# A change to a kernel

A Trainium2 kernel in raw Bass. Each change is traced through the code before it is run; then its result is given, and at the end why.

## The inputs

From the reference program:

~~~python
D_MODEL = 1024
BATCH = 1
SEQ = 256
DEPTH = 1
DEC_BATCH = 8
DEC_SEQ = 1
PAST_LEN = 2048
PAGE_SIZE = 128
RET_HEADS = 8
RET_DV = D_MODEL // RET_HEADS
RET_DK = RET_DV
RET_WIDTH = RET_HEADS * RET_DV
RET_CHUNK = 128
ROPE_BASE = 10000.0
RET_GN_EPS = 1e-5
RWKV_HEAD = 64
RWKV_HEADS = D_MODEL // RWKV_HEAD
RWKV_WIDTH = RWKV_HEADS * RWKV_HEAD
LORA_DECAY = max(32, int(round(D_MODEL ** 0.5 * 1.8 / 32)) * 32)
LORA_A = max(32, int(round(D_MODEL ** 0.5 * 1.8 / 32)) * 32)
LORA_G = max(32, int(round(D_MODEL ** 0.8 * 0.6 / 32)) * 32)
RWKV_GN_EPS = 64e-5
OFF_Q = 0
OFF_K = OFF_Q + RET_HEADS * RET_DK
OFF_V = OFF_K + RET_HEADS * RET_DK
OFF_GSW = OFF_V + RET_WIDTH
OFF_SHIFT = OFF_GSW + RET_WIDTH
N_SHIFT = 3 * RWKV_WIDTH + LORA_DECAY + LORA_A + LORA_G
OFF_GATE_A = OFF_SHIFT + N_SHIFT
OFF_GATE_B = OFF_GATE_A + D_MODEL
N_IN = OFF_GATE_B + D_MODEL
N_GROUPS = 4
EXPERTS_PER_GROUP = 8
N_EXPERTS = N_GROUPS * EXPERTS_PER_GROUP
TOP_K = 2
D_EXPERT = 256
~~~

The reference program's inputs, by name, type and shape:

~~~text
x_prompt: float32 [1, 256, 1024]
x_sample: float32 [8, 1, 1024]
state_ret: float32 [1, 8, 8, 128, 128]
state_rwkv: float32 [1, 8, 16, 64, 64]
state_shift: float32 [1, 8, 1024]
norm_mix: float32 [1, 1024]
w_in: float32 [1, 1024, 9504]
mu_shift: float32 [1, 3360]
ret_gn_w: float32 [1, 1024]
rwkv_w0: float32 [1, 1024]
rwkv_w2: float32 [1, 64, 1024]
rwkv_a0: float32 [1, 1024]
rwkv_a2: float32 [1, 64, 1024]
rwkv_g2: float32 [1, 160, 1024]
rwkv_k_k: float32 [1, 1024]
rwkv_k_a: float32 [1, 1024]
rwkv_r_k: float32 [1, 16, 64]
rwkv_lnx_w: float32 [1, 1024]
rwkv_lnx_b: float32 [1, 1024]
w_out: float32 [1, 1024, 1024]
norm_ffn: float32 [1, 1024]
router_group_w: float32 [1, 1024, 4]
router_group_b: float32 [1, 4]
router_expert_w: float32 [1, 1024, 32]
router_expert_b: float32 [1, 32]
expert_w_gate: float32 [1, 32, 1024, 256]
expert_w_up: float32 [1, 32, 1024, 256]
expert_w_down: float32 [1, 32, 256, 1024]
norm_final: float32 [1024]
~~~

## The kernel

This version passes the check below. Parts that the changes do not touch are left out, as marked.

~~~python
from contextlib import ExitStack
import numpy as np
import concourse.bass as bass
from concourse import mybir
ALU = mybir.AluOpType
ACT = mybir.ActivationFunctionType
F32 = mybir.dt.float32
F32R = mybir.dt.float32r
I32 = mybir.dt.int32
AX_X = mybir.AxisListType.X
P = 128
D = 1024
KT = D // P
TP = 256
TT = TP // P
B = 8
T = TP + B
# ... lines 18 to 20 left out
HD = 64
C = 64
NCH = TP // C
PAST = 2048
NG, EPG = 4, 8
NE = NG * EPG
DE = 256
CAP = 32
QE = 4
# ... lines 30 to 32 left out
RING = 19
STAGES = 3 * NQ
PIECES = QE * STAGES
EARLY = 10
# ... lines 37 to 53 left out
LOGW_C = -0.5 * float(np.exp(-0.5))
# ... lines 55 to 63 left out
    scale = P ** -0.5
# ... lines 65 to 74 left out
        for tt in range(TT):
# ... lines 76 to 144 left out
        self.top = nc.sbuf_top
        self.ring = nc.alloc_sbuf_tensor_at("ring", [P, RING * PIECE], F32, offset=nc.sbuf_top - 4 * RING * PIECE)
    def place(self, j):
        at = RING - 1 - j % RING
# ... lines 149 to 154 left out
def hybrid_moe_step(nc, a, o, k):
    w_in = a["w_in"][0].rearrange("(k p) c -> p k c", p=P)
    with ExitStack() as top:
        keep = {}
        def alloc(ctx, table, name, shape, dt=F32, side=None):
            table[name] = ctx.enter_context(nc.sbuf_tensor(name, shape, dt, side=side))
            return table[name]
        sem = Semaphores(nc)
        banks = top.enter_context(nc.psum_tensor("banks", [P, 8, 512], F32))
        psum = [banks[:, n] for n in range(8)]
        keep["banks"] = banks
        cst = {}
        for n in ("ident", "tri", "ones", "slot"):
            alloc(top, cst, "c_" + n, list(k[n].shape))
        x = alloc(top, keep, "x", [P, 3, D])
        xn = alloc(top, keep, "xn", [P, 3, D])
# ... lines 171 to 176 stand in the diff
        for n, handle in enumerate(early):
            sem.named[f"early{n}"] = handle
        moe_phase(nc, a, o, k, alloc, sem, psum, cst, keep, pieces)
        sem.next_phase()
def mixer_phase(nc, a, o, k, w_in, alloc, sem, psum, cst, keep, pieces, early):
    with ExitStack() as ctx:
        sb = {}
        def buf(name, shape):
            return alloc(ctx, sb, name, shape)
# ... lines 186 to 189 left out
        ident, one64, mean64, mean128 = (cst["c_" + n] for n in ("ident", "one64", "mean64", "mean128"))
        eps = keep["eps"]
        gbc = buf("gbc", [P, D])
        NROW = 5
        merged = buf("merged", [P, KT, T])
        sv, vsm = buf("sv", [P, P // B, B]), buf("vsm", [P, B])
        svt = buf("svt", [NROW * B, P])
        vbc = buf("vbc", [P, NROW, B, HD])
        st, prod = buf("st", [P, B, HD]), buf("prod", [P, B, HD])
        sa = buf("sa", [P, B])
        sy, syc, sysq, syr = (buf(nm, [P, KT, B]) for nm in ("sy", "syc", "sysq", "syr"))
# ... lines 201 to 211 left out
        wall = buf("wall", [P, KT, KT * P])
# ... lines 213 to 215 left out
        pr = xroom[:, 0:16 * C].rearrange("p (u n c) -> p u n c", u=4, n=4)
        la = xroom[:, 16 * C:24 * C].rearrange("p (u n c) -> p u n c", u=4, n=2)
        nroom = keep["xn"][:].rearrange("p t d -> p (t d)")
        at2w, at4w = (nroom[:, n * 8 * C:(n + 1) * 8 * C].rearrange("p (u n c) -> p u n c", u=4, n=2) for n in range(2))
# ... lines 220 to 237 left out
        stat = alloc(pro, sb, "stat", [P, 3, 4])
# ... lines 239 to 241 left out
        mult, add, sub = ALU.mult, ALU.add, ALU.subtract
        def mm(pe, out, lhsT, rhs, start, stop, loose=False):
            return nc.tensor.matmul(out, lhsT, rhs, start=start, stop=stop, skip_group_check=loose)
# ... lines 245 to 378 left out
        ygate, ybias = buf("ygate", [P, TP]), buf("ybias", [P, TP])
        mshift = [front_buf(f"mshift{n}", [P, TX + 1]) for n in range(3)]
        r, kx, vx = front_tok("r"), front_tok("kx"), tok("vx")
        thw, tha, gg = front_tok("thw"), front_tok("tha"), front_tok("gg")
# ... lines 383 to 393 left out
        a2, a4, nt, nn = (buf(nm, [P, 4, C]) for nm in ("a2", "a4", "nt", "nn"))
# ... lines 395 to 400 left out
        ycg, yt = buf("ycg", [P, TP]), buf("yt", [P, TP])
# ... lines 402 to 404 left out
        zst = [buf(f"zst{n}", [P, HD]) for n in range(NCH)]
        zout = buf("zout", [HD, 2, HD])
        ys, yc, ysq, yrs = tok("ys"), tok("yc"), tok("ysq"), tok("yrs")
# ... lines 408 to 413 left out
        os_ = ys
        osq, ors, oc = tok("osq"), tok("ors"), tok("oc")
        pj = [psum[0], psum[1]]
        M = psum[2:8]
# ... lines 418 to 421 left out
        def c4(x):
            return x[:, 0:4 * C].rearrange("p (u c) -> p u c", u=4)
        def beside(b, width, at=0, step=None):
            step = step or width
            return lambda ps, u: banks[ps, 2 + b + u % 2, u // 2 * step + at:u // 2 * step + at + width]
        def heads(b, width):
            return banks[:, 2 + b:4 + b, 0:2 * width].rearrange("p h (t c) -> p t h c", t=TT)
        def by_heads(x):
            return x.rearrange("p (t h) c -> p t h c", h=2)
# ... lines 431 to 442 left out
        def done(eng, name, i):
            eng.wait_ge(sem(name), i + 1)
        def past(eng, name, n):
            eng.wait_ge(sem(name), n)
# ... lines 447 to 476 left out
        def pe_pass(pe, i, n, wst):
            front, back = i is not None, n is not None
            late = back and not (isinstance(n, int) and n == 1)
            def meanwhile(kk_):
                if not front:
                    if kk_ == 0:
                        pe.wait_ge(sem("ga_tanh"), KT)
# ... lines 484 to 491 stand in the diff
                project(pe, i, U_RK, 1)
# ... lines 493 to 495 left out
            if back:
# ... lines 497 to 503 left out
                for t in range(TT):
                    for m, src in ((0, bt), (2, kt)):
                        for par in range(2):
                            at = slice(t * P + par * C, t * P + par * C + C)
# ... lines 508 to 510 left out
                for t in range(TT):
                    for par in range(2):
                        at = slice(t * P + par * C, t * P + par * C + C)
# ... lines 514 to 519 stand in the diff
                project(pe, i, U_R, 0)
                project(pe, i, U_R, 1)
            if back:
# ... lines 523 to 530 left out
                by_chunk(pe, lambda ps, u: c4(M[4])[ps, u, :], lambda ps, u: pr[ps, u, 2, :],
                         lambda ps, u: tmk[ps, u // 2, 2, HALF[u % 2]]).then_inc(sem("inverse_mm"), 1)
            if front:
# ... lines 534 to 557 stand in the diff
                mm(pe, pj[1][:, 0:T], one64[:], kks[:], True, True).then_inc(sem("projected"), 1)
                project(pe, i, U_Q, 0)
            if back:
# ... lines 561 to 563 left out
                by_chunk(pe, lambda ps, u: c4(M[0])[ps, u, :], lambda ps, u: a8i[ps, u, :], lambda ps, u: w2s[ps, u, :]).then_inc(sem("inverse_mm"), 1)
                past(pe, "rhs_ready", n)
                past(pe, "o_sq", n)
                mm(pe, M[4][:, 0:T], mean128[:], osq[:], True, True).then_inc(sem("ovar_mm"), 1)
# ... lines 568 to 574 stand in the diff
# ... lines 575 to 579 left out
                if late:
                    settle(pe)
# ... lines 582 to 588 stand in the diff
# ... lines 589 to 593 left out
# ... lines 594 to 600 stand in the diff
                settle(pe)
# ... lines 602 to 608 stand in the diff
# ... lines 609 to 644 left out
            for c in range(1, NCH):
                if back:
# ... lines 647 to 657 left out
                    for h in range(2):
                        hs = slice(HD * h, HD * h + HD)
# ... lines 660 to 671 stand in the diff
            if front:
# ... lines 673 to 680 left out
                nc.tensor.transpose(M[0][:, 0:P], krx[:].rearrange("p j r -> p (j r)"), ident[:])
# ... lines 682 to 689 stand in the diff
# ... lines 690 to 708 left out
                mm(pe, M[0][:, 0:T], mean128[:], os_[:], True, True).then_inc(sem("omean_mm"), 1)
        wst = {n: front_buf("wst_" + n, [P, P]) for n in ("w", "a", "ga", "gb")}
        def act_pass(act, i, n):
# ... lines 712 to 714 left out
            def y_root(m, bank):
                past(act, "yvar_mm", m)
                A.activation(yrs[:, 0:TP], bank[:, 0:TP], ACT.Sqrt, bias=eps[:, 1:2]).then_inc(sem("y_root"), 1)
# ... lines 718 to 772 left out
            if front:
# ... lines 774 to 779 left out
                A.activation(thg[:], pj[1][:, 0:T], ACT.Tanh, scale=0.5).then_inc(sem("gs_tanh"), 1)
            if back:
                past(act, "y_mm", n)
                for par in range(2):
                    last = A.copy(ys[:, 0:TP].rearrange("p (t a c) -> p t a c", t=TT, a=2)[:, :, par, :],
                                  YB[par][:, 0:TT * C].rearrange("p (t c) -> p t c", t=TT))
# ... lines 786 to 792 stand in the diff
                done(act, "kv8_mm", i)
                A.copy(ks8[:], M[0][:, 0:2 * P].rearrange("p (n c) -> p n c", n=2)).then_inc(sem("ks8_ready"), 1)
            if back:
                past(act, "yc_ready", n)
                A.activation(ysq[:, 0:TP], yc[:, 0:TP], ACT.Square).then_inc(sem("y_sq"), 1)
            if front:
# ... lines 799 to 805 stand in the diff
                A.copy(stp[:], M[4][:, 0:P]).then_inc(sem("stp_ready"), 1)
                done(act, "o_mm", i)
                A.copy(os_[:], M[5][:, 0:T]).then_inc(sem("o_copy"), 1)
                done(act, "svt_mm", i)
                last_pass(act, "scr_sent", 16 * i)
                A.copy(svt[:], M[1][0:NROW * B, 0:P]).then_inc(sem("svt_ready"), 1)
                projected(act, i, U_GB)
# ... lines 813 to 846 stand in the diff
                dve.wait_ge(sem("row_prod"), 2 * n + (at - 2))
# ... lines 848 to 850 left out
            def self_wait(name):
                done(dve, name, i)
# ... lines 853 to 878 left out
            if back:
# ... lines 880 to 885 left out
                for h in range(2):
                    last = V.tensor_tensor(la[:, h::2, :, :], M[2 + h][:, 0:TT * C].rearrange("p (t c) -> p t c", t=TT).unsqueeze(2).broadcast_to([P, TT, 2, C]),
# ... lines 888 to 912 stand in the diff
                V.tensor_tensor(kmod[:], kmod[:], kx[:], mult).then_inc(sem("kmod_ready"), 1)
                self_wait("lp_ready")
                V.tensor_tensor(lpx[:], lp[:], thw[:], sub).then_inc(sem("lpx_ready"), 1)
            if front:
                mix(2, "v", vx, U_RV)
            if back:
                inverse(dve, "a8", n)
                V.tensor_tensor(by_heads(a8i), heads(4, C), eye2, add).then_inc(sem("a8i_ready"), 1)
# ... lines 921 to 924 left out
            if back:
# ... lines 926 to 931 stand in the diff
                dve.wait_ge(sem("kk_step"), i * 3 + 1)
                V.reciprocal(kkn[:], kkn[:]).then_inc(sem("kk_step"), 1)
            if back:
                inverse(dve, "nt", n)
                V.tensor_copy(by_heads(nt[:]), heads(2, C)).then_inc(sem("nt_copy"), 1)
# ... lines 937 to 942 stand in the diff
                inverse(dve, "n2", n)
# ... lines 944 to 949 stand in the diff
# ... lines 950 to 973 left out
            for c in range(NCH):
# ... lines 975 to 979 left out
                if front:
# ... lines 981 to 987 left out
                    elif c == 2:
# ... lines 989 to 1000 stand in the diff
            if front:
# ... lines 1002 to 1005 left out
                V.tensor_tensor(vdiag[:], ks8[:, 1:2, :].broadcast_to([P, 2, P]), pair[:].unsqueeze(2).broadcast_to([P, 2, P]), mult).then_inc(sem("vdiag_ready"), 1)
# ... lines 1007 to 1022 left out
            if back:
# ... lines 1024 to 1038 stand in the diff
                self_wait("gates_ready")
# ... lines 1040 to 1047 stand in the diff
                V.scalar_tensor_tensor(out=ybias[:], in0=bonus[:, 0:TP], scalar=par("lnx_b"), in1=gg[:, 0:TP], op0=add, op1=mult)
                V.tensor_copy(spost[:, 0, bass.ds(i, 1), :].rearrange("p o b -> p (o b)"), bonus[:, TP:T])
                V.tensor_copy(spost[:, 1, bass.ds(i, 1), :].rearrange("p o b -> p (o b)"), gg[:, TP:T]).then_inc(sem("front_end"), 1)
# ... lines 1051 to 1082 left out
            def then(ins):
                count[0] += 1
                ins.then_inc(sem("state_step"), 1)
                pool.wait_ge(sem("state_step"), n * STEPS + (count[0] - STEPS))
# ... lines 1087 to 1107 left out
            pool.sem_inc(sem("rows_free"), 1)
# ... lines 1109 to 1113 left out
        def out_pass(eng, i, n):
# ... lines 1115 to 1120 left out
            if i is not None:
                settle(eng)
                done(eng, "stp_ready", i)
                eng.dma_start(o["ret_p"][0, 0][bass.ds(i, 1)].rearrange("o k v -> (o k) v"), stp[:]).then_inc(sem("stp_sent"), 16)
                settle(eng)
                done(eng, "snew_ready", i)
# ... lines 1127 to 1144 stand in the diff
                if s < KT:
                    projected(sp, KT - 1, use)
                    sp.dma_start(wall[:, s, :], wo[:, s, :]).then_inc(sem("wout_in"), 16)
            spread_rows(sp, KT)
            early_pieces(sp)
            sp.wait_ge(sem("y_mm"), KT)
            sp.dma_start(keep["x"][:, 0:2, :], a["x_prompt"][0].rearrange("(t p) d -> p t d", p=P)).then_inc(sem("x2_in"), 16)
            sp.dma_start(keep["x"][0:B, 2, :], a["x_sample"].rearrange("b t d -> (b t) d")).then_inc(sem("x2_in"), 16)
            sp.dma_start(gbc[:], a["norm_ffn"].partition_broadcast(P)).then_inc(sem("x2_in"), 16)
            sp.wait_ge(sem("x2_in"), 48)
        def early_pieces(sp):
# ... lines 1156 to 1158 left out
            sp.wait_ge(sem("stp_sent"), 16 * KT)
# ... lines 1160 to 1194 stand in the diff
            def then(ins):
# ... lines 1196 to 1211 stand in the diff
            def chan(m):
                return parc[:, PX[m], :].unsqueeze(2).broadcast_to([P, KT, B])
            then(V.tensor_tensor(syc[:], syc[:], chan("lnx_w"), mult))
            then(V.tensor_tensor(syc[:], syc[:], chan("lnx_b"), add))
# ... lines 1216 to 1228 stand in the diff
                sp_pass(sp, 0)
# ... lines 1230 to 1233 left out
            def _(pool):
# ... lines 1235 to 1243 left out
                pool.sem_inc(sem("rows_free"), 1)
                state_in(pool, 0)
                out_pass(pool, 0, None)
                with pool.Fori(1, KT) as i:
                    state_pass(pool, i)
# ... lines 1249 to 1254 stand in the diff
            @block.scalar
# ... lines 1256 to 1280 left out
def moe_phase(nc, a, o, k, alloc, sem, psum, cst, keep, pieces):
    mult, add, sub = ALU.mult, ALU.add, ALU.subtract
    SIZE = [P, P, B]
    with ExitStack() as ctx:
        sb = {}
        def buf(name, shape, dt=F32):
            return alloc(ctx, sb, name, shape, dt)
        ident, tri, ones, slot = (cst["c_" + n] for n in ("ident", "tri", "ones", "slot"))
        x, xn, stat, eps = keep["x"], keep["xn"], keep["xstat"], keep["eps"]
        alloc(ctx, sb, "ring_room", [P, RING * PIECE], side="right")
        place = pieces.place
# ... lines 1292 to 1310 stand in the diff
        gmask = buf("gmask", [P, 3, NG])
        gexp, gsum = buf("gexp", [P, 3, NG]), buf("gsum", [P, 3, 4])
# ... lines 1313 to 1325 left out
        def rows(tt):
# ... lines 1327 to 1337 left out
        with nc.Block() as block:
            def half_in(sp, j, src, hf, name):
                hc = slice(hf * 512, (hf + 1) * 512)
                sp.dma_start(place(j).rearrange("p (k f) -> p k f", f=D)[:, :, hc],
                             src.rearrange("(p k) f -> p k f", p=P)[:, :, hc]).then_inc(sem(name), 16)
            def load_round(sp, rnd):
# ... lines 1344 to 1355 left out
                for j in range(LAST, PIECES):
# ... lines 1357 to 1367 stand in the diff
                with sp.If(n_rounds > 1):
# ... lines 1369 to 1371 left out
                sp.dma_start(gfin, a["norm_final"].rearrange("(o d) -> o d", o=1).partition_broadcast(P)).then_inc(sem("gfin_in"), 16)
# ... lines 1373 to 1382 left out
                return n_rounds
# ... lines 1384 to 1393 stand in the diff
                mm = nc.tensor.matmul
                for kk in range(KT):
                    for tt in range(2):
                        at = (kk % 2) * TP + tt * P
# ... lines 1398 to 1409 stand in the diff
                        pe.wait_ge(sem("xnt_samples"), 1)
# ... lines 1411 to 1503 left out
                def last_scatter(n, hf):
                    pe.wait_ge(sem("scat_add"), 6 * n + AHEAD["scat_add"])
                    pe.wait_ge(sem(f"y_copy{hf}"), n + (1 + AHEAD[f"y_copy{hf}"]))
                    for tt in ORDER:
                        mm(end_bank(tt, hf)[rows(tt), :], SW[(NQ - 1) % 2][:, cols(tt)], ysb[:, hf * 512:(hf + 1) * 512], start=True, stop=True).then_inc(sem("scat_mm"), 1)
                loop(pe, one_round)
# ... lines 1510 to 1519 stand in the diff
                act.wait_ge(sem("gdiff_ready"), 1)
# ... lines 1521 to 1563 left out
            def _(dve):
                V = nc.vector
                step = [0]
                def then(ins):
# ... lines 1568 to 1577 stand in the diff
                V.memset(pos[:], 0.0)
                V.memset(lg[:], 0.0)
                V.tensor_scalar(slotm[:], slot[:, 0:CAP], -NOT_HERE, None, add)
                V.memset(gpad[:], -3.0e38)
# ... lines 1582 to 1594 stand in the diff
                for tt in range(3):
                    last = V.tensor_tensor(lg[rows(tt), tt, :], psum[0][rows(tt), tt * 64:tt * 64 + NG + NE], rb[rows(tt), :], add)
# ... lines 1597 to 1729 left out
~~~

## The check

Each version is built for the chip and then run in the instruction-level simulator with its race detector on. The run must end, and the outputs must be finite and agree with the reference within bounds. A version can fail by a data race, a semaphore race, a deadlock, NaN or inf, wrong values, a read of memory that it has not written, or a refusal by the build. The simulator fills memory that was never written with NaN and refuses most reads of bytes that still belong to an earlier tile.

## Change 1, to the kernel above

~~~diff
--- before.py
+++ after.py
@@ -171,6 +171,8 @@
         stat = alloc(top, keep, "xstat", [P, 3, 4])
         eps = alloc(top, keep, "eps", [P, 4])
         pieces = Pieces(nc, a)
+        alloc(top, keep, "rw", [P, KT, NG + NE])
+        alloc(top, keep, "rb", [P, NG + NE])
         early = [top.enter_context(nc.semaphore(f"early{n}")) for n in range(-(-EARLY // QE))]
         mixer_phase(nc, a, o, k, w_in, alloc, sem, psum, cst, keep, pieces, early)
         sem.next_phase()
@@ -484,8 +486,12 @@
                         pe.wait_ge(sem("gb_tanh"), KT)
                         pe.wait_ge(sem("wout_in"), 16 * KT)
                         pe.wait_ge(sem("prompt_merged"), KT - 2)
-                    if kk_ < KT - 2:
-                        w_out_part(pe, 0, [kk_])
+                    if kk_ == KT - 2:
+                        pe.wait_ge(sem("prompt_merged"), KT - 1)
+                    w_out_part(pe, 0, [kk_])
+            def second_tile(kk_):
+                if not front:
+                    w_out_part(pe, 1, [kk_])
             if front:
                 project(pe, i, U_RK, 0)
             if front:
@@ -514,6 +520,7 @@
                         for h, hs in enumerate(HALF):
                             last = mm(pe, M[2 + h][HALF[par], t * C:(t + 1) * C], ar[hs, t, 0, par * C:par * C + C], bt[hs, at], True, True)
                 last.then_inc(sem("prod"), 1)
+                meanwhile(0)
             if front:
                 bank_free(pe, i, U_A)
                 mm(pe, pj[0][:, 0:T], wst["a"][:], lwa[:], True, True).then_inc(sem("projected"), 1)
@@ -534,24 +541,21 @@
                 project(pe, i, U_RV, 0)
             if back:
                 settle(pe)
-                past(pe, "a2_copy", n)
-                past(pe, "w0_ready", n)
                 past(pe, "at2_copy", n)
                 past(pe, "a2i_ready", n)
                 by_chunk(pe, beside(2, C, 0, P), lambda ps, u: a2[ps, u, :], lambda ps, u: at2w[ps, u, 0, :], 0, 1).then_inc(sem("inverse_mm"), 1)
                 by_chunk(pe, beside(0, C), lambda ps, u: at2w[ps, u, 0, :], lambda ps, u: a2[ps, u, :], 0, 1).then_inc(sem("inverse_mm"), 1)
                 by_chunk(pe, beside(2, C, C, P), lambda ps, u: a2i[ps, u, :], lambda ps, u: at2w[ps, u, 1, :], 0, 1).then_inc(sem("inverse_mm"), 1)
-                meanwhile(0)
+                meanwhile(1)
             if front:
                 project(pe, i, U_RV, 1)
             if back:
                 settle(pe)
                 past(pe, "at4_copy", n)
-                past(pe, "a4_copy", n)
                 past(pe, "a4i_ready", n)
                 by_chunk(pe, beside(4, C), lambda ps, u: at4w[ps, u, 0, :], lambda ps, u: a4[ps, u, :], 1, 0).then_inc(sem("inverse_mm"), 1)
                 by_chunk(pe, beside(2, C), lambda ps, u: a4i[ps, u, :], lambda ps, u: at4w[ps, u, 1, :], 1, 0).then_inc(sem("inverse_mm"), 1)
-                meanwhile(1)
+                meanwhile(2)
             if front:
                 bank_free(pe, i, U_KK)
                 done(pe, "kk_sq", i)
@@ -568,7 +572,7 @@
                 if late:
                     past(pe, "y_sq", n - 1)
                     mm(pe, M[5][:, 0:TP], mean64[:], ysq[:, 0:TP], True, True).then_inc(sem("yvar_mm"), 1)
-                meanwhile(2)
+                meanwhile(3)
             if front:
                 project(pe, i, U_Q, 1)
             if back:
@@ -582,7 +586,7 @@
                     past(pe, "y_root", n - 1)
                 by_chunk(pe, beside(4, P), lambda ps, u: w3[ps, u, :],
                          lambda ps, u: rhs[ps, u].rearrange("p a b -> p (a b)"), 0, 1).then_inc(sem("inverse_mm"), 1)
-                meanwhile(3)
+                meanwhile(4)
             if front:
                 project(pe, i, U_K, 0)
             if back:
@@ -594,7 +598,7 @@
                 past(pe, "nti_ready", n)
                 past(pe, "x0_copy", n)
                 by_chunk(pe, beside(2, P), lambda ps, u: nti[ps, u, :], lambda ps, u: x0[ps, u, :], 1, 0).then_inc(sem("inverse_mm"), 1)
-                meanwhile(4)
+                meanwhile(5)
             if front:
                 project(pe, i, U_K, 1)
             if back:
@@ -602,7 +606,7 @@
                 past(pe, "n2i_ready", n)
                 past(pe, "y1_copy", n)
                 by_chunk(pe, lambda ps, u: v4(M[1])[ps, u, :], lambda ps, u: n2i[ps, u, :], lambda ps, u: y1[ps, u, :]).then_inc(sem("inverse_mm"), 1)
-                meanwhile(5)
+                meanwhile(6)
             if front:
                 bank_free(pe, i, U_G)
                 mm(pe, pj[0][:, 0:T], wst["ga"][:], lga[:], True, False)
@@ -660,12 +664,17 @@
                         last = mm(pe, YB[par][hs, t * C:(t + 1) * C], zst[c - 1][hs, :], q[hs, c * C:(c + 1) * C], False, True, True)
                     if c == NCH - 1:
                         last.then_inc(sem("y_mm"), 1)
+                    second_tile(c - 1)
                 if front:
                     project(pe, i, U_GS if c < 3 else U_GA, (c - 1) % 2)
             if back:
                 settle(pe)
                 past(pe, f"state{NCH - 1}", n)
-                nc.tensor.transpose(M[0][0:HD, 0:P], zst[NCH - 1][:], ident[:]).then_inc(sem("zt_mm"), 1)
+                nc.tensor.transpose(M[0 if front else 5][0:HD, 0:P], zst[NCH - 1][:], ident[:]).then_inc(sem("zt_mm"), 1)
+                if not front:
+                    pe.wait_ge(sem("rows_free"), KT + 1)
+                    mm(pe, M[4][:, 0:KT * B], mean64[:], sy[:].rearrange("p k b -> p (k b)"), True, True).then_inc(sem("symean"), 1)
+                    second_tile(NCH - 1)
                 past(pe, "y_copy", n)
                 mm(pe, M[1][:, 0:TP], mean64[:], ys[:, 0:TP], True, True).then_inc(sem("ymean_mm"), 1)
                 past(pe, "zt_copy", n)
@@ -682,8 +691,12 @@
                 nc.tensor.transpose(M[0][:, P:2 * P], vrx[:].rearrange("p j r -> p (j r)"), ident[:]).then_inc(sem("kv8_mm"), 1)
                 project(pe, i, U_GA, 1)
             if not front:
+                second_tile(NCH)
+                pe.wait_ge(sem("sysq_ready"), 1)
+                mm(pe, M[4][:, KT * B:2 * KT * B], mean64[:], sysq[:].rearrange("p k b -> p (k b)"), True, True).then_inc(sem("syvar"), 1)
+                past(pe, "zt_copy", n)
                 past(pe, "y_sq", n)
-                mm(pe, M[2][:, 0:TP], mean64[:], ysq[:, 0:TP], True, True).then_inc(sem("yvar_mm"), 1)
+                mm(pe, M[5][:, 0:TP], mean64[:], ysq[:, 0:TP], True, True).then_inc(sem("yvar_mm"), 1)
             if front:
                 done(pe, "sc_ready", i)
                 done(pe, "kvt_copy", i)
@@ -786,7 +799,10 @@
                 last.then_inc(sem("y_copy"), 1)
                 past(act, "zt_mm", n)
                 act.wait_ge(sem("zout_free"), n)
-                A.copy(zout[:], M[0][0:HD, 0:P].rearrange("p (h c) -> p h c", h=2)).then_inc(sem("zt_copy"), 1)
+                A.copy(zout[:], M[0 if front else 5][0:HD, 0:P].rearrange("p (h c) -> p h c", h=2)).then_inc(sem("zt_copy"), 1)
+            if not front:
+                act.wait_ge(sem("syc_ready"), 1)
+                A.activation(sysq[:], syc[:], ACT.Square).then_inc(sem("sysq_ready"), 1)
             if front:
                 done(act, "kvt_mm", i)
                 A.copy(kvt[:], v4(M[3])).then_inc(sem("kvt_copy"), 1)
@@ -799,7 +815,9 @@
                 projected(act, i, U_GA)
                 A.activation(ga[:], pj[0][:, 0:T], ACT.Tanh, scale=0.5).then_inc(sem("ga_tanh"), 1)
             if not front:
-                y_root(n, M[2])
+                act.wait_ge(sem("syvar"), 1)
+                A.activation(syr[:].rearrange("p k b -> p (k b)"), M[4][:, KT * B:2 * KT * B], ACT.Sqrt, bias=eps[:, 1:2]).then_inc(sem("syroot"), 1)
+                y_root(n, M[5])
             if front:
                 done(act, "stp_mm", i)
                 last_pass(act, "stp_sent", i * 16)
@@ -813,34 +831,34 @@
                 A.activation(gb[:], pj[1][:, 0:T], ACT.Tanh, scale=0.5).then_inc(sem("gb_tanh"), 1)
                 done(act, "oc_ready", i)
                 A.activation(osq[:], oc[:], ACT.Square).then_inc(sem("o_sq"), 1)
+        def prompt_tile(m):
+            return merged[:, bass.ds(m - 1, 1), 0:TP].rearrange("p o t -> p (o t)")
+        def y_inverse(dve, m):
+            past(dve, "y_root", m)
+            nc.vector.reciprocal(yrs[:, 0:TP], yrs[:, 0:TP]).then_inc(sem("y_step"), 1)
+        def y_merge(dve, m):
+            dve.wait_ge(sem("y_step"), m * 2 - 1)
+            nc.vector.tensor_tensor(yt[:], ycg[:], yrs[:, 0:TP], mult).then_inc(sem("y_step"), 1)
+            dve.wait_ge(sem("y_step"), m * 2)
+            nc.vector.tensor_tensor(prompt_tile(m), prompt_tile(m), yt[:], add).then_inc(sem("prompt_merged"), 1)
         def dve_pass(dve, i, n):
             V = nc.vector
             front, back = i is not None, n is not None
             late = back and not (isinstance(n, int) and n == 1)
-            def prompt_tile(m):
-                return merged[:, bass.ds(m - 1, 1), 0:TP].rearrange("p o t -> p (o t)")
             def norm_part(c):
                 if c == 0:
                     past(dve, "o_root", n)
-                    V.reciprocal(ors[:], ors[:]).then_inc(sem("o_inv"), 1)
+                    V.reciprocal(ors[:], ors[:]).then_inc(sem("o_step"), 1)
                 elif c == 1:
-                    past(dve, "o_inv", n)
-                    V.tensor_tensor(oc[:], oc[:], ors[:], mult).then_inc(sem("on"), 1)
-                    past(dve, "on", n)
+                    dve.wait_ge(sem("o_step"), n * 2 - 1)
+                    V.tensor_tensor(oc[:], oc[:], ors[:], mult).then_inc(sem("o_step"), 1)
+                    dve.wait_ge(sem("o_step"), n * 2)
                     V.tensor_tensor(prompt_tile(n), oc[:, 0:TP], sg[:, 0:TP], mult)
                     V.tensor_tensor(spost[:, 2, bass.ds(n - 1, 1), :].rearrange("p o b -> p (o b)"), oc[:, TP:T], sg[:, TP:T], mult).then_inc(sem("ret_out"), 1)
                 elif late and c == 2:
-                    y_inverse(n - 1)
+                    y_inverse(dve, n - 1)
                 elif late:
-                    y_merge(n - 1)
-            def y_inverse(m):
-                past(dve, "y_root", m)
-                V.reciprocal(yrs[:, 0:TP], yrs[:, 0:TP]).then_inc(sem("y_inv"), 1)
-            def y_merge(m):
-                past(dve, "y_inv", m)
-                V.tensor_tensor(yt[:], ycg[:], yrs[:, 0:TP], mult).then_inc(sem("y_step"), 1)
-                past(dve, "y_step", m)
-                V.tensor_tensor(prompt_tile(m), prompt_tile(m), yt[:], add).then_inc(sem("prompt_merged"), 1)
+                    y_merge(dve, n - 1)
             c2 = "p (t c) -> p t c"
             def row_sum(at):
                 out = sa[:] if at == 1 else sy[:, bass.ds(n - 1, 1), :].rearrange("p o b -> p (o b)")
@@ -888,25 +906,24 @@
                                            mlo[:].unsqueeze(1).broadcast_to([P, TT, 2, C]), mult)
                 last.then_inc(sem("l_masked"), 1)
                 past(dve, "masked", n)
-                V.tensor_tensor(at2w[:, :, 1, :], pr[:, :, 0, :], cst["c_id64"][:].unsqueeze(1).broadcast_to([P, 4, C]), add).then_inc(sem("w0_ready"), 1)
+                V.tensor_tensor(at2w[:, :, 1, :], pr[:, :, 0, :], cst["c_id64"][:].unsqueeze(1).broadcast_to([P, 4, C]), add)
             if front:
                 done(dve, "w_tanh", i)
-                V.tensor_scalar(thw[:], thw[:], LOGW_C, LOGW_C, mult, add).then_inc(sem("lw_ready"), 1)
+                V.tensor_scalar(thw[:], thw[:], LOGW_C, LOGW_C, mult, add)
                 done(dve, "a_tanh", i)
                 V.tensor_scalar(tha[:], tha[:], 0.5, 0.5, mult, add).then_inc(sem("a_ready"), 1)
             if back:
                 inverse(dve, "a2", n)
-                V.tensor_copy(a2[:], c4(M[0])).then_inc(sem("a2_copy"), 1)
+                V.tensor_copy(a2[:], c4(M[0]))
                 V.tensor_tensor(a2i[:], c4(M[0]), eye, add).then_inc(sem("a2i_ready"), 1)
             if front:
                 mix(0, "r", r, U_R)
-                self_wait("lw_ready")
+                self_wait("a_ready")
                 V.tensor_tensor_scan(lp[:], scanm[:], thw[:], 0.0, mult, add).then_inc(sem("lp_ready"), 1)
-                self_wait("a_ready")
                 V.tensor_scalar(kmod[:], tha[:], par("k_a"), par("om_ka"), mult, add).then_inc(sem("km_part"), 1)
             if back:
                 inverse(dve, "a4", n)
-                V.tensor_copy(by_heads(a4[:]), heads(0, C)).then_inc(sem("a4_copy"), 1)
+                V.tensor_copy(by_heads(a4[:]), heads(0, C))
                 V.tensor_tensor(by_heads(a4i), heads(0, C), eye2, add).then_inc(sem("a4i_ready"), 1)
             if front:
                 self_wait("km_part")
@@ -926,6 +943,8 @@
                 inverse(dve, "w3", n)
                 V.tensor_copy(w3, c4(M[0])).then_inc(sem("w3_ready"), 1)
                 row_sum(1)
+                if not front:
+                    norm_part(0)
             if front:
                 done(dve, "kk_root", i)
                 V.tensor_scalar(kkn[:], kkn[:], 1e-12, None, ALU.max).then_inc(sem("kk_step"), 1)
@@ -937,6 +956,8 @@
                 V.tensor_tensor(by_heads(nti[:]), heads(2, C), eye2, add).then_inc(sem("nti_ready"), 1)
                 inverse(dve, "x0", n)
                 V.tensor_copy(by_heads(x0[:]), heads(4, P)).then_inc(sem("x0_copy"), 1)
+                if not front:
+                    norm_part(2)
             if front:
                 rotary("q", U_Q, (0, 1), qr)
             if back:
@@ -944,6 +965,9 @@
                 V.tensor_tensor(by_heads(n2i[:]), heads(0, C), eye2, add).then_inc(sem("n2i_ready"), 1)
                 inverse(dve, "y1", n)
                 V.tensor_copy(by_heads(y1), heads(2, P)).then_inc(sem("y1_copy"), 1)
+                if not front:
+                    norm_part(1)
+                    norm_part(3)
             if front:
                 self_wait("q_rope")
                 rotary("k", U_K, (2, 3), kr)
@@ -989,12 +1013,15 @@
                         V.tensor_tensor(bt[:], ba[:, 0:TP], en[:, 0:TP], mult)
                     else:
                         V.tensor_tensor(kt[:], kmod[:, 0:TP], en[:, 0:TP], mult).then_inc(sem("abkr_ready"), 1)
-                if back:
+                if back and front:
                     norm_part(c)
             if front:
                 done(dve, "sc_mm", i)
                 dve.wait_ge(sem("rdec_in"), 16 * (i + 1))
                 V.tensor_tensor(sc[:], M[4][:, 0:TP + P], rdec[:], mult).then_inc(sem("sc_ready"), 1)
+            if not front:
+                dve.wait_ge(sem("symean"), 1)
+                V.tensor_tensor(syc[:].rearrange("p k b -> p (k b)"), sy[:].rearrange("p k b -> p (k b)"), M[4][:, 0:KT * B], sub).then_inc(sem("syc_ready"), 1)
             if back:
                 past(dve, "ymean_mm", n)
                 V.tensor_tensor(yc[:, 0:TP], ys[:, 0:TP], M[1][:, 0:TP], sub).then_inc(sem("yc_ready"), 1)
@@ -1024,15 +1051,13 @@
                 past(dve, "yc_ready", n)
                 V.tensor_tensor(ycg[:], yc[:, 0:TP], ygate[:], mult).then_inc(sem("ycg_ready"), 1)
                 past(dve, "ret_out", n)
-                V.tensor_tensor(prompt_tile(n), prompt_tile(n), ybias[:], add).then_inc(sem("bias_in"), 1)
-            if not front:
-                past(dve, "ycg_ready", n)
-                y_inverse(n)
-                y_merge(n)
+                V.tensor_tensor(prompt_tile(n), prompt_tile(n), ybias[:], add)
             if front:
                 if back:
                     past(dve, f"state{NCH - 1}", n)
                 V.tensor_copy(epc[:], ep[:, C - 1:TP:C])
+                done(dve, "omean_mm", i)
+                V.tensor_tensor(oc[:], os_[:], M[0][:, 0:T], sub).then_inc(sem("oc_ready"), 1)
                 done(dve, "gb_tanh", i)
                 V.tensor_scalar(ga[:], ga[:], 0.25, 0.25, mult, add)
                 V.tensor_scalar(gb[:], gb[:], 0.5, 0.5, mult, add).then_inc(sem("gates_ready"), 1)
@@ -1040,8 +1065,6 @@
                 self_wait("gs_silu")
                 V.scalar_tensor_tensor(out=sg[:], in0=sg[:], scalar=par("gn_w"), in1=ga[:], op0=mult, op1=mult)
                 V.tensor_tensor(gg[:], gg[:], gb[:], mult).then_inc(sem("rgate_ready"), 1)
-                done(dve, "omean_mm", i)
-                V.tensor_tensor(oc[:], os_[:], M[0][:, 0:T], sub).then_inc(sem("oc_ready"), 1)
                 self_wait("rgate_ready")
                 self_wait("bonus_sum")
                 V.tensor_scalar(ygate[:], gg[:, 0:TP], par("lnx_w"), None, mult)
@@ -1127,18 +1150,21 @@
                 eng.dma_start(o["ret_s"][0].rearrange("b h k v -> k h b v")[:, bass.ds(i, 1), :, :].rearrange("k o b v -> k (o b) v"), snew).then_inc(sem("snew_sent"), 16)
         scr_rows = nc.dram_tensor("scr_rows", [2, NROW, B, HD], F32, kind="Internal").ap()
         SIZE = [P, P, B]
+        junk = vbc[:, 0:2].rearrange("p m b k -> p (m b k)")
+        OUT = ((psum[0], psum[1]), (M[2], M[0]))
         def w_out_part(pe, tt, kks):
             rows = slice(0, SIZE[tt])
             for kk_ in kks:
                 for hf in range(2):
-                    last = mm(pe, psum[2 * tt + hf][rows, :], merged[:, kk_, tt * P:tt * P + SIZE[tt]], wall[:, kk_, hf * 512:(hf + 1) * 512],
+                    last = mm(pe, OUT[tt][hf][rows, :], merged[:, kk_, tt * P:tt * P + SIZE[tt]], wall[:, kk_, hf * 512:(hf + 1) * 512],
                               kk_ == 0, kk_ == KT - 1, True)
             return last
         def w_out_samples(pe):
             for kk_ in range(KT):
                 for c in range(4):
-                    mm(pe, psum[4][c * 32:c * 32 + B, 0:D // 4], merged[:, kk_, TP:T], wall[:, kk_, c * (D // 4):(c + 1) * (D // 4)],
-                       kk_ == 0, kk_ == KT - 1, True)
+                    last = mm(pe, M[3][c * 32:c * 32 + B, 0:D // 4], merged[:, kk_, TP:T], wall[:, kk_, c * (D // 4):(c + 1) * (D // 4)],
+                              kk_ == 0, kk_ == KT - 1, True)
+            last.then_inc(sem("so_mm"), 1)
         def sp_tail(sp):
             wo = a["w_out"][0].rearrange("(k p) c -> p k c", p=P)
             for use, s in slot_of.items():
@@ -1160,35 +1186,36 @@
             sp.wait_ge(sem("snew_sent"), 16 * KT)
             for j in range(EARLY):
                 pieces.load(sp, j).then_inc(early[j // QE], 16)
+            rw, rb = keep["rw"], keep["rb"]
+            sp.dma_start(rw[:, :, 0:NG], a["router_group_w"][0].rearrange("(p k) c -> p k c", p=P)).then_inc(early[-1], 16)
+            sp.dma_start(rw[:, :, NG:NG + NE], a["router_expert_w"][0].rearrange("(p k) c -> p k c", p=P)).then_inc(early[-1], 16)
+            sp.dma_start(rb[:, 0:NG], a["router_group_b"].partition_broadcast(P)).then_inc(early[-1], 16)
+            sp.dma_start(rb[:, NG:NG + NE], a["router_expert_b"].partition_broadcast(P)).then_inc(early[-1], 16)
         def pe_tail(pe):
-            past(pe, "yc_ready", KT)
-            w_out_part(pe, 1, range(KT - 2))
-            pe.wait_ge(sem("prompt_merged"), KT - 1)
-            for tt in range(TT):
-                w_out_part(pe, tt, [KT - 2])
+            w_out_part(pe, 1, [KT - 3])
+            w_out_part(pe, 1, [KT - 2])
+            past(pe, "zt_copy", KT)
+            pe.wait_ge(sem("merged_all"), 1)
+            w_out_samples(pe)
             pe.wait_ge(sem("prompt_merged"), KT)
             w_out_part(pe, 0, [KT - 1]).then_inc(sem("wo_mm"), 1)
             w_out_part(pe, 1, [KT - 1]).then_inc(sem("wo_mm"), 1)
-            pe.wait_ge(sem("rows_free"), KT + 1)
-            mm(pe, psum[7][:, 0:KT * B], mean64[:], sy[:].rearrange("p k b -> p (k b)"), True, True).then_inc(sem("symean"), 1)
-            pe.wait_ge(sem("sysq_ready"), 1)
-            mm(pe, psum[6][:, 0:KT * B], mean64[:], sysq[:].rearrange("p k b -> p (k b)"), True, True).then_inc(sem("syvar"), 1)
-            pe.wait_ge(sem("merged_all"), 1)
-            w_out_samples(pe)
         def act_tail(act):
-            act.wait_ge(sem("syc_ready"), 1)
-            nc.scalar.activation(sysq[:], syc[:], ACT.Square).then_inc(sem("sysq_ready"), 1)
-            act.wait_ge(sem("syvar"), 1)
-            nc.scalar.activation(syr[:].rearrange("p k b -> p (k b)"), psum[6][:, 0:KT * B], ACT.Sqrt, bias=eps[:, 1:2]).then_inc(sem("syroot"), 1)
+            A, stat = nc.scalar, keep["xstat"]
             act.wait_ge(sem("wout_in"), 16 * KT)
             act.wait_ge(sem("projected"), KT * USES)
-            for tt in range(TT):
-                act.wait_ge(sem("x1_ready"), tt + 1)
-                if tt:
-                    act.wait_ge(sem("x1_sq"), tt)
-                nc.scalar.activation(keep["xn"][:, 2, :], keep["x"][:, tt, :], ACT.Square, accum_out=keep["xstat"][:, tt, 0:1]).then_inc(sem("x1_sq"), 1)
-            act.wait_ge(sem("x1_sq"), TT)
-            nc.scalar.activation(keep["xstat"][:, 0:TT, 1:2], keep["xstat"][:, 0:TT, 0:1], ACT.Sqrt, scale=1.0 / D, bias=eps[:, 2:3]).then_inc(sem("x1_root"), 1)
+            act.wait_ge(sem("rows_free"), KT + 1)
+            for at, tt in enumerate((2, 0, 1)):
+                m = slice(0, SIZE[tt])
+                act.wait_ge(sem("x1_ready"), at + 1)
+                act.wait_ge(sem("x1_free"), at)
+                A.activation(junk[m, :], keep["x"][m, tt, :], ACT.Square, accum_out=stat[m, tt, 0:1]).then_inc(sem("x1_sq"), 1)
+                act.wait_ge(sem("x1_sq"), at + 1)
+                A.activation(stat[m, tt, 1:2], stat[m, tt, 0:1], ACT.Sqrt, scale=1.0 / D, bias=eps[m, 2:3]).then_inc(sem("x1_root"), 1)
+                if tt == 2:
+                    act.wait_ge(sem("x1_inv"), 1)
+                    A.activation(junk[m, :], keep["x"][m, tt, :], ACT.Copy, scale=stat[m, tt, 2:3]).then_inc(sem("xs_scaled"), 1)
+                    act.sem_inc(sem("x1_free"), 2)
         def dve_tail(dve):
             V = nc.vector
             step = [0]
@@ -1196,16 +1223,6 @@
                 step[0] += 1
                 ins.then_inc(sem("tail_step"), 1)
                 dve.wait_ge(sem("tail_step"), step[0])
-            V.memset(keep["xstat"][:], 1.0)
-            dve.wait_ge(sem("x2_in"), 48)
-            for tt in range(TT):
-                dve.wait_ge(sem("wo_mm"), tt + 1)
-                for hf in range(2):
-                    hc = slice(hf * 512, (hf + 1) * 512)
-                    last = V.tensor_tensor(keep["x"][:, tt, hc], keep["x"][:, tt, hc], psum[2 * tt + hf][:], add)
-                last.then_inc(sem("x1_ready"), 1)
-            dve.wait_ge(sem("symean"), 1)
-            V.tensor_tensor(syc[:].rearrange("p k b -> p (k b)"), sy[:].rearrange("p k b -> p (k b)"), psum[7][:, 0:KT * B], sub).then_inc(sem("syc_ready"), 1)
             dve.wait_ge(sem("syroot"), 1)
             then(V.reciprocal(syr[:], syr[:]))
             then(V.tensor_tensor(syc[:], syc[:], syr[:], mult))
@@ -1216,13 +1233,42 @@
             then(V.tensor_tensor(syc[:], syc[:], spost[:, 0], add))
             then(V.tensor_tensor(syc[:], syc[:], spost[:, 1], mult))
             V.tensor_tensor(merged[:, :, TP:T], syc[:], spost[:, 2], add).then_inc(sem("merged_all"), 1)
-            stat = keep["xstat"]
-            dve.wait_ge(sem("x1_root"), 1)
-            then(V.reciprocal(stat[:, 0:TT, 2:3], stat[:, 0:TT, 1:2]))
+            past(dve, "ycg_ready", KT)
+            y_inverse(dve, KT)
+            y_merge(dve, KT)
+            x, xn, stat = keep["x"], keep["xn"], keep["xstat"]
+            then(V.memset(stat[:], 1.0))
+            dve.wait_ge(sem("x2_in"), 48)
+            dve.wait_ge(sem("so_mm"), 1)
+            for c in range(4):
+                cc = slice(c * (D // 4), (c + 1) * (D // 4))
+                last = V.tensor_tensor(x[0:B, 2, cc], x[0:B, 2, cc], M[3][c * 32:c * 32 + B, 0:D // 4], add)
+            last.then_inc(sem("x1_ready"), 1)
+            def inverse_root(at, tt):
+                dve.wait_ge(sem("x1_root"), at + 1)
+                V.reciprocal(stat[0:SIZE[tt], tt, 2:3], stat[0:SIZE[tt], tt, 1:2]).then_inc(sem("x1_inv"), 1)
             for tt in range(TT):
-                V.scalar_tensor_tensor(out=keep["xn"][:, tt, :].rearrange("p (k c) -> p c k", k=KT),
-                                       in0=keep["x"][:, tt, :].rearrange("p (c k) -> p c k", k=KT), scalar=stat[:, tt, 2:3],
+                dve.wait_ge(sem("wo_mm"), tt + 1)
+                for hf in range(2):
+                    hc = slice(hf * 512, (hf + 1) * 512)
+                    last = V.tensor_tensor(x[:, tt, hc], x[:, tt, hc], OUT[tt][hf][:], add)
+                last.then_inc(sem("x1_ready"), 1)
+                if tt == 0:
+                    inverse_root(0, 2)
+            for tt in range(TT):
+                inverse_root(tt + 1, tt)
+                dve.wait_ge(sem("x1_inv"), tt + 2)
+                V.scalar_tensor_tensor(out=xn[:, tt, :].rearrange("p (k c) -> p c k", k=KT),
+                                       in0=x[:, tt, :].rearrange("p (c k) -> p c k", k=KT), scalar=stat[:, tt, 2:3],
                                        in1=gbc[:].rearrange("p (c k) -> p c k", k=KT), op0=mult, op1=mult)
+        def pool_tail(pool):
+            past(pool, "y_mm", KT)
+            nc.gpsimd.memset(keep["xn"][:, 2, :], 0.0).then_inc(sem("xn2_zero"), 1)
+            pool.wait_ge(sem("x2_in"), 48)
+            pool.wait_ge(sem("xn2_zero"), 1)
+            pool.wait_ge(sem("xs_scaled"), 1)
+            nc.gpsimd.tensor_tensor(keep["xn"][0:B, 2, :].rearrange("p (k c) -> p c k", k=KT),
+                                    junk[0:B, :].rearrange("p (c k) -> p c k", k=KT), gbc[0:B, :].rearrange("p (c k) -> p c k", k=KT), mult)
         with nc.Block() as block:
             @block.sync
             def _(sp):
@@ -1249,6 +1295,7 @@
                     out_pass(pool, i, i)
                 state_pass(pool, KT)
                 out_pass(pool, None, KT)
+                pool_tail(pool)
                 for nm in ("stp_sent", "snew_sent"):
                     pool.wait_ge(sem(nm), 16 * KT)
                 pool.wait_ge(sem("zout_free"), KT + 1)
@@ -1292,19 +1339,16 @@
         FIRST_LATE = RING - 2
         late = pieces.ring[:, 0:2 * PIECE]
         xnt = late[:, 0:KT * T].rearrange("p (k t) -> p k t", k=KT)
-        gffn = late[:, KT * T:KT * T + D]
         assert all(j % RING != 1 for j in range(PIECES - 3 * QE, PIECES))
         gfin, junk_end = place(1)[:, 0:D], place(1)[:, D:2 * D]
         ysb = buf("ysb", [P, D])
-        junk = ysb
         xg = [buf(f"xg{n}", [P, KT, P]) for n in range(2)]
         G = [buf(f"G{n}", [P, 3, QE, CAP]) for n in range(2)]
         Gw = [buf(f"Gw{n}", [P, 3, QE, CAP]) for n in range(2)]
         SW = [buf(f"SW{n}", [P, T]) for n in range(2)]
         th = buf("th", [P, DE])
         hT = buf("hT", [P, DE // P, P])
-        rw = buf("rw", [P, KT, NG + NE])
-        rb = buf("rb", [P, NG + NE])
+        rw, rb = keep["rw"], keep["rb"]
         lg = buf("lg", [P, 3, NG + NE])
         gpad = buf("gpad", [P, 3, 8])
         top, topi, topf = buf("topv", [P, 3, 8]), buf("topi", [P, 3, 8], mybir.dt.uint32), buf("topf", [P, 3, 8])
@@ -1357,11 +1401,6 @@
                     half_in(sp, j, a["expert_w_down"][0, NE - QE + j - LAST], 1, "last_in")
             @block.sync
             def _(sp):
-                sp.dma_start(gffn[0:B, :], a["norm_ffn"].partition_broadcast(B)).then_inc(sem("gffn_in"), 16)
-                sp.dma_start(rw[:, :, 0:NG], a["router_group_w"][0].rearrange("(p k) c -> p k c", p=P)).then_inc(sem("rw_in"), 16)
-                sp.dma_start(rw[:, :, NG:NG + NE], a["router_expert_w"][0].rearrange("(p k) c -> p k c", p=P)).then_inc(sem("rw_in"), 16)
-                sp.dma_start(rb[:, 0:NG], a["router_group_b"].partition_broadcast(P)).then_inc(sem("rw_in"), 16)
-                sp.dma_start(rb[:, NG:NG + NE], a["router_expert_b"].partition_broadcast(P)).then_inc(sem("rw_in"), 16)
                 load_round(sp, 0)
                 sp.wait_ge(sem("rounds_ready"), 1)
                 n_rounds = sp.value_load(rounds_i[0:1, 0:1], min_val=1, max_val=MAX_ROUNDS)
@@ -1384,10 +1423,9 @@
             AHEAD = {"hx_done": 1, "scat_add": 6, "y_copy0": 1, "y_copy1": 1, "hT_copy": 2, "scat_mm": 7, "ht_mm": 1, "xg_copy": 1, "xg_mm": 2, "swt_mm": 2}
             @block.gpsimd
             def _(pool):
-                nc.gpsimd.memset(xn[:, 2, :], 0.0).then_inc(sem("xn2_zero"), 1)
                 for j in range(EARLY):
                     if j % QE == 0:
-                        pool.wait_ge(sem(f"early{j // QE}"), 16 * min(QE, EARLY - j))
+                        pool.wait_ge(sem(f"early{j // QE}"), 16 * (QE if EARLY - j > QE else EARLY - j + 4))
                     pool.sem_inc(sem(f"piece_in{j}"), 16)
             @block.tensor
             def _(pe):
@@ -1398,12 +1436,11 @@
                         last = nc.tensor.transpose(psum[kk // 2][:, at:at + P], xn[:, tt, kk * P:(kk + 1) * P], ident[:])
                     if kk % 2:
                         last.then_inc(sem("xnt_mm"), 1)
-                pe.wait_ge(sem("rw_in"), 64)
+                pe.wait_ge(sem(f"early{(EARLY - 1) // QE}"), 16 * ((EARLY - 1) % QE + 1 + 4))
                 for tt in range(3):
                     if tt == 0:
                         pe.wait_ge(sem("xnt_copy"), KT // 2)
                     if tt == 2:
-                        pe.wait_ge(sem("xn2_ready"), 1)
                         for kk in range(KT):
                             last = nc.tensor.transpose(psum[6][:, kk * B:(kk + 1) * B], xn[0:B, 2, kk * P:(kk + 1) * P], ident[0:B, 0:B])
                         last.then_inc(sem("xnt_samples_mm"), 1)
@@ -1510,10 +1547,6 @@
             @block.scalar
             def _(act):
                 A = nc.scalar
-                act.wait_ge(sem("x1_ready"), 1)
-                A.activation(junk[0:B, :], x[0:B, 2, :], ACT.Square, accum_out=stat[0:B, 2, 0:1]).then_inc(sem("x1_sq"), 1)
-                act.wait_ge(sem("x1_sq"), 1)
-                A.activation(stat[0:B, 2, 1:2], stat[0:B, 2, 0:1], ACT.Sqrt, scale=1.0 / D, bias=eps[0:B, 2:3]).then_inc(sem("x1_root"), 1)
                 for b in (2, 3):
                     act.wait_ge(sem("xnt_mm"), b + 1)
                     A.copy(xnt[:, 2 * b:2 * b + 2, 0:TP], psum[b][:].rearrange("p (k t) -> p k t", k=2)).then_inc(sem("xnt_copy"), 1)
@@ -1568,10 +1601,6 @@
                     step[0] += 1
                     ins.then_inc(sem("router_step"), 1)
                     dve.wait_ge(sem("router_step"), step[0])
-                for c in range(4):
-                    cc = slice(c * (D // 4), (c + 1) * (D // 4))
-                    last = V.tensor_tensor(x[0:B, 2, cc], x[0:B, 2, cc], psum[4][c * 32:c * 32 + B, 0:D // 4], add)
-                last.then_inc(sem("x1_ready"), 1)
                 for name, value in AHEAD.items():
                     dve.sem_inc(sem(name), value)
                 V.memset(gmask[:], 0.0)
@@ -1582,13 +1611,6 @@
                 for b in (0, 1):
                     dve.wait_ge(sem("xnt_mm"), b + 1)
                     V.tensor_copy(xnt[:, 2 * b:2 * b + 2, 0:TP], psum[b][:].rearrange("p (k t) -> p k t", k=2)).then_inc(sem("xnt_copy"), 1)
-                dve.wait_ge(sem("x1_root"), 1)
-                then(V.reciprocal(stat[0:B, 2, 2:3], stat[0:B, 2, 1:2]))
-                dve.wait_ge(sem("gffn_in"), 16)
-                dve.wait_ge(sem("xn2_zero"), 1)
-                V.scalar_tensor_tensor(out=xn[0:B, 2, :].rearrange("p (k c) -> p c k", k=KT),
-                                       in0=x[0:B, 2, :].rearrange("p (c k) -> p c k", k=KT), scalar=stat[0:B, 2, 2:3],
-                                       in1=gffn[0:B, :].rearrange("p (c k) -> p c k", k=KT), op0=mult, op1=mult).then_inc(sem("xn2_ready"), 1)
                 dve.wait_ge(sem("xnt_samples_mm"), 1)
                 V.tensor_copy(xnt[:, :, TP:T], psum[6][:, 0:KT * B].rearrange("p (k b) -> p k b", k=KT)).then_inc(sem("xnt_samples"), 1)
                 dve.wait_ge(sem("logit_mm"), 1)
~~~

### Trace

1. The diff in order:
- `rw`, `rb` become top-level SBUF buffers.
- PE: `meanwhile` moves one stage earlier and covers kk 0..6. `second_tile` adds tile 1 of the output projection in `(M[2], M[0])`. Waits `a2_copy`, `w0_ready`, `a4_copy` go. The last `zt` moves to `M[5]`, `symean`/`syvar` to `M[4]`, the last `yvar` to `M[5]`.
- ACT: last `zt_copy` source, `sysq`, `syr`, `y_root` from `M[5]`.
- DVE: `o_step` replaces `o_inv`/`on`; `y_step` is counted twice per merge; the last pass runs norm parts 0, 2, 1, 3 early; `syc` moves into the pass; `lw_ready`, `bias_in` go; `oc` moves earlier.
- Tails: `junk` is `vbc[:, 0:2]`; samples use `M[3]` and `so_mm`; router DMAs join `early[-1]`; ACT runs tiles 2, 0, 1 with `x1_free`; new `inverse_root`; new `pool_tail`.
- MoE phase: sample norm, `gffn`, `rw_in`, `xn2_ready` removed.

2. Removed copy waits. `V.tensor_copy(a2[:], ...)` precedes the `a2i_ready` instruction on the same DVE queue, and the Trainium skill's GPSIMD-free statement for VectorE is a strict FIFO with a drain between ops. PE waits `a2i_ready`, which is the later instruction. The same shape holds for `a4`, for `at2w` half 1 before `a2i_ready`, and for `thw` before `a_ready`. These close by the later increment.

3. Counters. For n = 1, `o_step` goes 0→1 and part 1 waits 1, then 2 after the multiply. For n = 8 the waits are 15 and 16. `y_step` for m = 1 waits 1 and 2; for m = 4, 7 and 8; for m = 8, 15 and 16. In the last pass part 2 (`y_inverse(7)`) precedes part 3 (`y_merge(7)`). Each wait matches exactly the completed prefix.

4. Projection tile 0. `meanwhile(0)` waits `prompt_merged` at 6, covering `merged` 0..5; those come from the passes before. kk = 6 waits for 7. Does DVE reach 7 without PE? The merge follows `y1_copy`, which needs only matmuls issued earlier, and its `y_root` follows the `yvar_mm` issued at the `meanwhile(3)` stage. No cycle appears. `pj` readers are released by `ga_tanh` and `gb_tanh` at 8.

5. Projection tile 1. The indices are 0, 1, 2 in the loop (c = 1, 2, 3), then 3, then 4, then 5 and 6 in `pe_tail`, then 7: each once, start at 0 and stop at 7. Banks are `M[2]` = psum[4] and `M[0]` = psum[2]. `M[2]` and `M[0]` were last read by DVE's add into `q`, which PE awaits through `q_ready`. The definition of `YB` and the state banks are left out, so an overlap there cannot be settled from the printed lines.

6. Sample statistics. `symean` writes `M[4]` columns 0..63 and DVE reads them into `syc`; ACT squares after `syc_ready`; PE writes columns 64..127 after `sysq_ready`. So no PE write meets the DVE read in the bank. `yvar` in `M[5]` waits `zt_copy`. Could the DVE wait on `symean` block the row sum that the pool needs before `rows_free` reaches 9? The place of `row_sum(2)` is left out, so this stays undecided.

7. Router loads. `early[2]` receives j = 8, 9 (32) plus four DMAs (64), 96 in all. Pool: j = 8 gives `EARLY - j + 4` = 6, so 96. PE: 16 * (9 % 4 + 1 + 4) = 96. Both wait for the full total. The new names `rw`, `rb` are written in `early_pieces` before that count.

8. ACT and DVE tail. x1_ready 1 is the sample tile, 2 tile 0, 3 tile 1. ACT at = 0 squares, takes the root, and waits `x1_inv` 1. DVE gives it in `inverse_root(0, 2)`, after adding tile 0, which needs only `wo_mm` 1. No deadlock. `stat` is filled by a memset that is itself waited on before `x1_ready`.

9. Lifetime of `junk`, first trip. It is 2 * 8 * 64 = 1024 floats of `vbc`, and ACT waits `rows_free` at 9 before touching it. At tt = 2, ACT writes `A.activation(junk[m, :], ..., ACT.Copy, scale=...)` with m = 0..7 and increments `xs_scaled`. Pool then waits `xs_scaled` at 1 and reads `junk[0:B, :]` in its `tensor_tensor`. The producer to consumer direction is ordered.

10. Next trip, at = 1, tt = 0. ACT executes `act.wait_ge(sem("x1_ready"), 2)` and `act.wait_ge(sem("x1_free"), 1)`, then the Square writes `junk[0:128, :]`, the same bytes on partitions 0..7. Who raises `x1_free`? The only line is `act.sem_inc(sem("x1_free"), 2)`, issued by ACT itself right after the scaled copy. Pool's `tensor_tensor` carries no increment at all, and nothing on ACT waits for it. Could `x1_ready` 2 carry the order? It comes from DVE's add of tile 0, which DVE issues without any wait on Pool; ACT already needed DVE past that add to receive `x1_inv`. So both conditions are met immediately, and the Square can overwrite the scaled samples while Pool reads 1024 elements. Trip at = 2 repeats the same write, with `x1_free` ≥ 2 already satisfied. The Trainium skill says engines are independent and ordered only by semaphores, so this write-after-read has no order on any schedule.

11. Remaining places. The memset of `xn[:, 2, :]` waits `y_mm` at 8; other occupants of that row are left out. Pool's multiply waits `xn2_zero`, and `gbc` has `x2_in` at 48. Operands are all SBUF, legal for Pool. The added top-level bytes are 1152 + 144 per partition, replacing equal ones in the MoE phase. The moved `oc` waits `omean_mm` and reads `M[0]` before later reuse.

12. Weighing: the left-out `YB` banks and `row_sum(2)` place leave doubts without evidence of a fault. The unguarded overwrite of `junk` by ACT against Pool's read is structural, and a race detector should report it whatever the timing. The forecast is a data race on the `vbc` bytes.

Verdict before the run: it fails with a data race (chance of passing: 5 in 100).

### Result

The version failed with a data race.

~~~text
RaceCondition: Single-core race (core 0)
WRITE(vbc) without proper synchronization with prior op WRITE(vbc) which is Activation instruction #363, but this WRITE is only synchronized with Activation instructions through #362.
Prior Instruction I-937 : ACT Activation wait:S[x1_inv]>=1 out=[dt.float32@vbc_set:[[2560, 8], [1, 1024]]] in=[dt.float32@x_set+2048:[[3072, 8], [1, 1024]], 0, dt.float32@xstat_set+10:[[12, 8], [1, 1]], 0] func=ActivationFunctionType.Copy  update:S[xs_scaled]++1
Current Instruction I-941 : ACT Activation wait:S[x1_free]>=1 out=[dt.float32@vbc_set:[[2560, 128], [1, 1024]], dt.float32@xstat_set:[[12, 128], [1, 1]]] in=[dt.float32@x_set:[[3072, 128], [1, 1024]], 0, 1, 0] func=ActivationFunctionType.Square  update:S[x1_sq]++1
~~~

## Trying a fix

Step 10 names the fault: ACT's sequencer `sem_inc` satisfies I-941's `x1_free` wait before I-937, the scaled copy, need have finished. Pool's completed multiply must raise `x1_free`; that orders both the copy and Pool's read. Trip 2 needs no second increment: its predecessor is ordered by `x1_sq`.

~~~diff
--- before.py
+++ after.py
@@ -1209,5 +1209,5 @@
                 m = slice(0, SIZE[tt])
                 act.wait_ge(sem("x1_ready"), at + 1)
-                act.wait_ge(sem("x1_free"), at)
+                act.wait_ge(sem("x1_free"), min(at, 1))
                 A.activation(junk[m, :], keep["x"][m, tt, :], ACT.Square, accum_out=stat[m, tt, 0:1]).then_inc(sem("x1_sq"), 1)
                 act.wait_ge(sem("x1_sq"), at + 1)
@@ -1216,5 +1216,4 @@
                     act.wait_ge(sem("x1_inv"), 1)
                     A.activation(junk[m, :], keep["x"][m, tt, :], ACT.Copy, scale=stat[m, tt, 2:3]).then_inc(sem("xs_scaled"), 1)
-                    act.sem_inc(sem("x1_free"), 2)
         def dve_tail(dve):
             V = nc.vector
@@ -1269,5 +1268,5 @@
             pool.wait_ge(sem("xs_scaled"), 1)
             nc.gpsimd.tensor_tensor(keep["xn"][0:B, 2, :].rearrange("p (k c) -> p c k", k=KT),
-                                    junk[0:B, :].rearrange("p (c k) -> p c k", k=KT), gbc[0:B, :].rearrange("p (c k) -> p c k", k=KT), mult)
+                                    junk[0:B, :].rearrange("p (c k) -> p c k", k=KT), gbc[0:B, :].rearrange("p (c k) -> p c k", k=KT), mult).then_inc(sem("x1_free"), 1)
         with nc.Block() as block:
             @block.sync
~~~

The copy raises `xs_scaled`, Pool waits for it, and Pool's completion releases the next Square, so both vbc hazards close. The single increment meets the waits of 1 in trips 1 and 2. Pool's multiply needs nothing from those later trips, so no cycle appears in the printed lines. No buffer or semaphore name is added. The remaining risk is a fault that the early stop hid, in the final `xn` writes or the MoE phase. Chance of passing: 82 in 100.

The patched version passed the check.

The pass confirms the order from `xs_scaled` through Pool's multiply to `x1_free`; the patched version was not run on a chip. It cures the fault: the release now comes from the completed reader, and the reader had waited for the Copy. Tile 0's Square now waits for Pool's multiply; the overlap that this removes is the racing one, since both use `junk`. For tile 1 the wait for 1 is already met and adds nothing. The printed lines show no other place to mend.

## Why change 1 failed

The deciding rule is that the release of a scratch buffer must follow the completion of its earlier users. The Trainium skill's PSUM page says that a semaphore increment on a trailing nop is not a completion signal, and the `sem_inc` here likewise follows the Copy with no wait for its completion. That the race detector asks for this order even between two writes of one engine comes from the message.

Before the change the tail's Squares wrote `keep["xn"][:, 2, :]`, each after a wait on `x1_sq` for the one before. The samples were scaled in a single DVE instruction in the MoE phase, so no Pool instruction read a scratch row.

Both writes of the named pair are on ACT, whose queue is strict FIFO, and the message alone does not show that this pair would do harm on a chip. The same missing order lets the Square overwrite samples that Pool is still reading; engines are ordered only by semaphores, so a chip could give wrong values (not run).

The trace in hindsight. The forecast was right, but the pair differs: step 10 chose ACT's Square against Pool's read, while the message names ACT's Copy against ACT's Square. Step 10 did identify the right bytes, the right Square and the ineffective `x1_free`; it never asked whether that `sem_inc` waits for the Copy. The recounts in steps 7, 9 and 11 hold: 96 on `early[2]`, 1024 elements of `junk`, and 1152 + 144 bytes. Step 5's `YB` banks and step 6's row sum rested on left-out lines; the patched version leaves both unchanged and passed, so the check found no fault there. The patched version closes step 10's pair as well, because Pool's multiply now raises `x1_free`.

To carry over. When a scratch buffer is reused across a loop trip, check that the semaphore guarding the overwrite shows the completion of the earlier writer and of every reader, for example because a reader that itself waited for the writer raises it, and that it is not raised by a standalone `sem_inc` issued after them without a wait for their completion.
